# A change to a kernel

A Trainium2 kernel in raw Bass. Each change is traced through the code before it is run; then its result is given, and at the end why.

## The inputs

From the reference program:

~~~python
D_MODEL = 1024
BATCH = 1
SEQ = 512
DEPTH = 1
N_HEADS = 16
HEAD_DIM = D_MODEL // N_HEADS
N_MIXERS = 2
CHUNK = 64
LEFT_CHUNKS = 8
BAND = (LEFT_CHUNKS + 1) * CHUNK
REL_CLIP = 128
N_REL = (CHUNK - 1) + REL_CLIP + 1
Q_BLOCK = 128
D_FF = int(math.ceil(D_MODEL * 8 / 3 / 256) * 256)
N_A_LAYERS = (DEPTH + N_MIXERS - 1) // N_MIXERS
RMS_EPS = 1e-6
N_BRANCH = 4
BRANCH_WIDTH = 512
EPS = 1e-6
GM_GROUPS = 4
GM_CHUNK = 128
GM_GROUP_DIM = BRANCH_WIDTH // GM_GROUPS
DSA_HEADS = 4
DSA_HEAD_DIM = BRANCH_WIDTH // DSA_HEADS
DSA_LATENT = 128
IDX_HEADS = 4
IDX_DIM = 64
TOPK_MAX = 256
CONV_WIDTH = 3
FOX_HEADS = 4
FOX_HEAD_DIM = BRANCH_WIDTH // FOX_HEADS
W = BRANCH_WIDTH
IN_SPLITS = (
    W, W, W,
    W, DSA_LATENT, IDX_HEADS * IDX_DIM, IDX_DIM, IDX_HEADS, W,
    W, W, W, W,
    W, W, W, FOX_HEADS, W,
    N_BRANCH * D_MODEL,
)
IN_WIDTH = sum(IN_SPLITS)
_drawn_inputs = setup_inputs
def setup_inputs(seed=0):
    out = dict(first_inputs(seed))
    for name, value in second_inputs(seed + 1).items():
        if name != "x":
            out[name + "_2"] = value
    return out
def setup_inputs(seed=0):
    import zlib
    import numpy as np
    out = dict(_drawn_inputs(seed))
    spreads = {}
    factors = {'g_post_mix': 3.314,
     'g_pre_ffn': 3.199,
     'g_post_ffn': 4.819,
     'norm_g_2': 4.023,
     'gm_ln_g_2': 28.183,
     'gm_ln_b_2': 64.0,
     'gm_b_s_2': 6.193,
     'dsa_kv_g_2': 22.882,
     'dsa_w_uk_2': 4.159,
     'fox_b_f_2': 50.424}
    for name, (base, spread) in spreads.items():
        noise = np.random.default_rng([zlib.crc32(name.encode()), seed]).standard_normal(out[name].shape)
        drawn = base * np.exp(spread * noise) if base else spread * noise
        out[name] = __import__('jax').numpy.asarray(drawn.astype(out[name].dtype))
    for name, factor in factors.items():
        out[name] = (out[name] * factor).astype(out[name].dtype)
    return out
~~~

## The kernel

This version passes the check below. Parts that the changes do not touch are left out, as marked.

~~~python
from contextlib import ExitStack
import numpy as np
import concourse.bass as bass
from concourse import mybir
F32 = mybir.dt.float32
F32R = mybir.dt.float32r
ACT = mybir.ActivationFunctionType
ALU = mybir.AluOpType
AX_X = mybir.AxisListType.X
P = 128
S = 512
TT = S // P
D = 1024
# ... lines 14 to 25 left out
W = 512
# ... lines 27 to 54 left out
PRODUCTS = 7
# ... lines 56 to 59 left out
X, V, Z, Y = range(4)
# ... lines 61 to 72 left out
ROW_LEFT = ("a11", "a12", "s1", "s4", "s2", "s3", "a22")
ROW_BANK = (X, V, Z, Z, X, X, X)
GROUPS = [f"down{b}" for b in range(N_DOWN)] + [f"quad{f}" for f in range(len(GATE_QUADS))] + ["out"]
OUT_OPERANDS = ("21", "sum4", "11", "sum1", "sum2", "pair", "22")
OUT_LEFT = {"a12": (0, 0), "a22": (0, ST), "a11": (KW, 0), "s1": (KW, ST), "s2": (0, 0), "s3": (0, ST), "s4": (KW, 0)}
OUT_BANK = (Z, Y, X, V, X, X, V)
OUT_AHEAD, OUT_RING = (0, 1, 3), (2, 4, 5, 6)
OUT_TILES = (2, 3, 0, 1)
AHEAD_AT = (3, 5)
# ... lines 82 to 91 stand in the diff
           9: [("s3", 0)], 10: [("s3", 1)], 11: [("s3", 2)]}
DOWN_ORDER = [(b, r) for b in range(N_DOWN) for r in range(2)]
DOWN_LAST = [(0, 0), (0, 1), (1, 0), (2, 0), (1, 1), (2, 1)]
def plan():
    first, use, done, n, e, open_blocks = {}, {}, [], 0, 0, 0
    def add(name, blocks, uses):
# ... lines 98 to 123 left out
    for j in range(PRODUCTS):
        order = DOWN_LAST if j == PRODUCTS - 1 else DOWN_ORDER
        done += [("down_full", 2 * N_DOWN * j + order.index((b, 1)) + 1) for b in range(N_DOWN)]
# ... lines 127 to 136 left out
    for half in range(2):
        add(f"branch_{ORDER[0]}{half}", 1, 4)
    for br, f in GATE_QUADS.items():
# ... lines 140 to 142 left out
        for half in range(2 if f >= 2 else 0):
            add(f"branch_{br}{half}", 1, 4)
# ... lines 145 to 150 left out
def places():
    slot, loads, at, summed, blocks, ordinary, count = {}, {}, {}, {}, 0, 0, [0] * 5
    strassen = {}
    for g, name in enumerate(GROUPS):
        if name.startswith("down"):
            for j, part in enumerate(ROW_OPERANDS):
                strassen[FIRST["down"] + N_DOWN * j + g - GROUPS.index("down0")] = g, part
# ... lines 158 to 169 left out
    while b < N_OPERANDS:
# ... lines 171 to 180 left out
        if b in strassen:
# ... lines 182 to 186 left out
            if part in SUMS:
                summed[b] = len(SUMS) * g + SUMS.index(part)
# ... lines 189 to 196 left out
    for j in OUT_AHEAD:
        g, part = GROUPS.index("out"), OUT_OPERANDS[j]
        if part in SUMS:
            summed["ahead", j] = len(SUMS) * g + SUMS.index(part)
# ... lines 201 to 217 left out
NORMS = [("pre0", t) for t in range(TT)]
# ... lines 219 to 223 left out
NORMS += [("ln", t) for t in range(TT)] + [("c", t) for t in range(TT)] + [("final", t) for t in OUT_TILES]
# ... lines 225 to 227 left out
for _name, _t in NORMS:
    if _name == "final":
        SQUARES += {2: [("finala", 0), ("finala", 1), ("finala", 2), ("finalb", 2)], 3: [("finala", 3), ("finalb", 3)]}.get(_t, [("finalb", _t)])
# ... lines 231 to 238 left out
SQUARES.append(("finalc", OUT_TILES[-1]))
SCOL = {n: i for i, n in enumerate(SQUARES)}
def build(nc, dram, out):
    ctx = ExitStack()
    with ctx:
# ... lines 244 to 250 left out
        with nc.sbuf_tensor("xT_f32", [P, 2, KD, S], F32) as xT_f32:
# ... lines 252 to 256 left out
        g_post = sb("g_post", [P, D])
# ... lines 258 to 319 left out
        left_raw["s2"], left_raw["s4"], left_raw["s3"] = left_raw["a11"], left_raw["a12"], left_raw["s1"]
# ... lines 321 to 350 left out
        wukT = g_post[:, 0:S].rearrange("p (a b) -> p a b", b=P)
        wuv = g_post[:, S:2 * S].rearrange("p (a b) -> p a b", b=P)
# ... lines 353 to 362 left out
        pair = (slice(0, HD), slice(HD, P))
        mT_hi, mT_lo = act_hi[:, 0:KD, :], act_lo[:, 0:KD, :]
        merged_at = {"a12": merged[:, 0:KW, 0:ST], "a22": merged[:, 0:KW, ST:S], "a11": merged[:, KW:KD, 0:ST], "a21": merged[:, KW:KD, ST:S]}
        out_x = xT_f32[:, 0, :, :].rearrange("p c s -> p (c s)").rearrange("p (t d) -> p t d", d=D)
        out_m = [view(12040, D), view(8192, D), view(2048, D), view(3072, D)]
# ... lines 368 to 386 left out
        first_rounded, first_rest = sem("first_rounded"), sem("first_rest")
# ... lines 388 to 393 left out
        x2_spilled, x2_loaded, aconst_loaded, out_stored = sem("x2_spilled"), sem("x2_loaded"), sem("aconst_loaded"), sem("out_stored")
# ... lines 395 to 400 left out
        xpose_done, xT_rounded, xT_split = sem("xpose_done"), sem("xT_rounded"), sem("xT_split")
# ... lines 402 to 426 left out
        merged_rounded, merged_split = sem("merged_rounded"), sem("merged_split")
        ahead_loaded = [sem(f"ahead_loaded{i}") for i in range(len(OUT_AHEAD))]
        ahead_rounded, ahead_split = sem("ahead_rounded"), sem("ahead_split")
        pool_gained = sem("pool_gained")
        out_left, out_full, out_added = sem("out_left"), sem("out_full"), sem("out_added")
# ... lines 432 to 434 left out
        out_gained, out_a_ready, out_b_ready = sem("out_gained"), sem("out_a_ready"), sem("out_b_ready")
# ... lines 436 to 449 left out
        def columns_of(b):
            if FIRST["up0"] <= b < FIRST["a_v"]:
                chunks = KW
                if b >= FIRST["down"]:
                    lo, hi = DOWN_CHUNKS[(b - FIRST["down"]) % N_DOWN]
                    chunks = hi - lo
                return [slice(0, 2 * W), slice(2 * W, W * chunks)]
# ... lines 457 to 464 stand in the diff
        def left_count(name, p):
            return KW + 2 * (list(OUT_LEFT).index(name) - 2) + p + 1
        def last_add(t, half):
            return max(n for n, (_, _, *place) in enumerate(OUT_ADDS) if place == [t, half]) + 1
        def step(steps, n):
            for _ in range(n):
# ... lines 471 to 476 left out
        def part_columns(i):
            return slice(BLK // PARTS * i, BLK // PARTS * (i + 1))
        stream = dram["weights"]
        out_rows = out.rearrange("(t p) d -> p t d", p=P)
        pre_use = {"pre0": 0, "pre1": 1, "pre2": 2}
        def half_at(name, t, j):
            return FIRST_HALVES.index((t, j)) if name == "pre0" else 2 * (TT * pre_use[name] + t) + j
        halves = ("post1", "post2", "final")
# ... lines 485 to 495 left out
        def _(sp):
# ... lines 497 to 519 left out
            out_tok = out_rows
            sp.dma_start(x_sb[:, 0, :], x_tok[:, 0, :]).then_inc(x_tile[0], 16)
            def first_block(b):
                for h, what in ((0, w_half[b]), (1, w_loaded[b])):
                    part = slice(BLK // 2 * h, BLK // 2 * h + BLK // 2)
# ... lines 525 to 531 left out
            sp.dma_start(g_post[:, :], dram["g_post_mix"].partition_broadcast(P)).then_inc(gpost_loaded, 16)
# ... lines 533 to 557 left out
            sp.dma_start(g_post[:, :], dram["g_post_ffn"].partition_broadcast(P)).then_inc(gpost_loaded, 16)
# ... lines 559 to 565 left out
            sp.dma_start(g_post[:, 0:W], dram["ln_g"].partition_broadcast(P)).then_inc(gpost_loaded, 16)
            sp.dma_start(g_post[:, W:2 * W], dram["ln_b"].partition_broadcast(P)).then_inc(gpost_loaded, 16)
# ... lines 568 to 587 left out
            sp.dma_start(g_post[:, :], dram["final_g"].partition_broadcast(P)).then_inc(gpost_loaded, 16)
# ... lines 589 to 604 left out
            loads(quad + 2, quad + 3)
            sp.wait_ge(bank_full, USE["branch_c1"] + KW)
            load_ahead(1)
            loads(quad + 3, FIRST["out"] + 1)
            sp.wait_ge(quad_full, 2 * PRODUCTS * len(QUADS))
            load_ahead(2)
# ... lines 611 to 620 stand in the diff
            nc.gpsimd.memset(ident[:, :], 0.0).then_inc(ident_made, 1)
            nc.gpsimd.memset(cmask[:, :], 0.0).then_inc(masks_made, 1)
            pool.wait_ge(ident_made, 1)
            nc.gpsimd.affine_select(out=ident[:, :], in_=ident[:, :], compare_op=ALU.not_equal, fill=1.0, base=0,
                                    pattern=[[-1, P]], channel_multiplier=1).then_inc(ident_made, 1)
            pool.wait_ge(masks_made, 2)
# ... lines 627 to 635 left out
            def root(name, t):
                n = NCOL[name, t]
                pool.wait_ge(var_done, n + 1)
                nc.gpsimd.tensor_tensor(rstd[:, n:n + 1], var[:, n:n + 1], minus_half[:, :], ALU.pow).then_inc(rstd_done, 1)
# ... lines 640 to 721 left out
                pool.wait_ge(score_added, IDX_H * t)
                nc.gpsimd.affine_select(out=sel[t][:, P * t:P * (t + 1)], in_=sel[t][:, P * t:P * (t + 1)], compare_op=ALU.is_ge,
                                        fill=ACAUSAL, base=0, pattern=[[-1, P]], channel_multiplier=1).then_inc(score_masked, 1)
            step(weight_sums, 8 * len(GROUPS))
            pool.wait_ge(chain_summed, 16 * 6 * len(GROUPS))
# ... lines 727 to 740 stand in the diff
            def split_parts(b):
                if b >= N_OPERANDS:
                    return
                if b >= RING:
                    if b in LOADS:
# ... lines 746 to 753 left out
                for i, cols in enumerate(columns_of(b)):
# ... lines 755 to 760 left out
                    nc.scalar.activation(w_hi[SPLIT_AT[b]][:, cols], w_raw[SLOT[b]][:, cols], ACT.Copy)\
# ... lines 762 to 774 left out
            def round_xT(name, t, js=(0, 1)):
                for j in js:
                    q = half_at(name, t, j)
                    act.wait_ge(xpose_done, q + 1)
                    nc.scalar.activation(xT_hi[:, 4 * j:4 * j + 4, P * t:P * t + P], xp[q % 4][:, :].rearrange("p (c s) -> p c s", s=P),
                                         ACT.Copy).then_inc(xT_rounded, 1)
# ... lines 781 to 843 left out
            def bias_load(h):
                if h < HEADS:
                    if h >= 4:
                        act.wait_ge(s_ready, TT * (h - 3))
                    for rows, cols in ((slice(CHUNK, P), slice(0, BIAS_W)), (slice(0, CHUNK), slice(0, BIAS_W - CHUNK))):
                        act.dma_start(biases[h % 4][rows, cols], dram["bias"][h, rows, cols]).then_inc(bias_loaded[h % 4], 16)
            def first_squares(t):
                act.wait_ge(x_tile[t], 16)
                sum_squares("pre0", t, x_sb[:, t, :])
            def round_first(t):
                act.wait_ge(cols_made, 1)
                act.wait_ge(xpose_done, half_at("pre0", t, 0) + 1)
                for c in range(KW):
                    nc.scalar.activation(xT_hi[:, c, P * t:P * t + P], xp[half_at("pre0", t, 0)][:, P * c:P * c + P], ACT.Copy,
                                         scale=g_cols[:, c:c + 1]).then_inc(first_rounded if c < KW - 1 else xT_rounded, 1)
            act.dma_start(g_rows, dram["g_first"].rearrange("(a b) -> a b", b=P)[0:KW, :]).then_inc(rows_loaded, 16)
            parts = split_parts(0)
            first_squares(0)
            first_squares(1)
            step(parts, 3)
# ... lines 864 to 867 left out
            round_xT("pre0", 0, (1,))
            step(parts, 2)
            round_xT("pre0", 1, (1,))
            first_squares(3)
            round_xT("pre0", 2)
            round_xT("pre0", 3)
# ... lines 874 to 923 left out
            def round_up_form(n):
                act.wait_ge(up_made, FORMS.index(n) + 1)
                nc.scalar.activation(up_form_hi[n], up_form_raw[n], ACT.Copy).then_inc(up_rounded, 1)
            def round_left(j, b):
# ... lines 928 to 932 left out
                else:
                    act.wait_ge(left_made, LEFT_MADE.index((name, b)) + 1)
# ... lines 935 to 1094 left out
            for j in range(KW):
                e = USE["a_uz"] + 2 * j
                step(small, sum(map(len, SMALL_AT[j])) - (KW if j == 0 else 0))
# ... lines 1098 to 1150 left out
            for half in range(2):
                b = FIRST[f"branch_{ORDER[0]}{half}"]
                for c in range(KW):
                    read_out(merged[:, KW * half + c, :], USE[f"branch_{ORDER[0]}{half}"] + c)
# ... lines 1155 to 1163 left out
            def split_ahead(i):
                act.wait_ge(ahead_loaded[i], 16)
                for n in range(PARTS):
                    cols = part_columns(n)
                    nc.scalar.activation(w_hi[AHEAD_SLOT + i][:, cols], w_raw[AHEAD_RAW + i][:, cols], ACT.Copy).then_inc(ahead_rounded, 1)
            def gate_quad(br):
# ... lines 1170 to 1180 left out
                for i in range(PRODUCTS):
# ... lines 1182 to 1207 left out
                    if br == ORDER[-1] and i in AHEAD_AT:
                        split_ahead(AHEAD_AT.index(i))
# ... lines 1210 to 1238 left out
            def round_left(name):
                for p in range(2):
# ... lines 1241 to 1244 left out
                    else:
                        act.wait_ge(out_left, 2 * (list(OUT_LEFT).index(name) - 3) + p + 1)
                        if name != "s1":
                            act.wait_ge(out_full, {"s2": 2, "s3": 4, "s4": 6}[name])
                        raw = merged_at[{"s1": "a21", "s2": "a11", "s3": "a21", "s4": "a12"}[name]]
                    nc.scalar.activation(mT_hi[:, chunks, tok], raw[:, 2 * p:2 * p + 2, :], ACT.Copy, scale=-1.0 if name == "s2" else 1.0)\
                        .then_inc(merged_rounded, 1)
# ... lines 1252 to 1268 stand in the diff
            split(FIRST["out"] + 1)
            round_left("s2")
            split(FIRST["out"] + 2)
            round_left("s3")
            round_left("s4")
            split(FIRST["out"] + 3)
            for t in range(2):
                squares_out("finala", t, last_add(t, 0), left)
# ... lines 1277 to 1288 stand in the diff
                if b >= N_OPERANDS:
                    return
                for i, cols in enumerate(columns_of(b)):
                    if (b, i) == (0, 1):
                        continue
                    if (b, i) == (0, 2):
# ... lines 1295 to 1297 left out
                    nc.vector.tensor_tensor(w_lo[SPLIT_AT[b]][:, cols], w_raw[SLOT[b]][:, cols], w_hi[SPLIT_AT[b]][:, cols].bitcast(F32),
# ... lines 1299 to 1302 left out
            def begin_variance(name, t):
                n, first = NCOL[name, t], SCOL[name + "a", t]
                dve.wait_ge(sumsq_done, first + 1)
                nc.vector.tensor_scalar(var[:, n:n + 1], sumsq[:, first:first + 1], 1.0 / D, EPS, ALU.mult, ALU.add).then_inc(var_begun, 1)
            def variance(name, t, width):
                n = NCOL[name, t]
                if name in halves:
                    second = SCOL[name + "b", t]
                    dve.wait_ge(sumsq_done, second + 1)
                    dve.wait_ge(var_begun, TT * halves.index(name) + t + 1)
                    nc.vector.scalar_tensor_tensor(out=var[:, n:n + 1], in0=sumsq[:, second:second + 1], scalar=1.0 / width, in1=var[:, n:n + 1],
                                                   op0=ALU.mult, op1=ALU.add).then_inc(var_done, 1)
                else:
                    only = SCOL[name, t]
                    dve.wait_ge(sumsq_done, only + 1)
                    nc.vector.tensor_scalar(var[:, n:n + 1], sumsq[:, only:only + 1], 1.0 / width, EPS, ALU.mult, ALU.add).then_inc(var_done, 1)
            def scale_rows(out_, in_, name, t, other, op=ALU.mult):
                n = NCOL[name, t]
                dve.wait_ge(rstd_done, n + 1)
                return nc.vector.scalar_tensor_tensor(out=out_, in0=in_, scalar=rstd[:, n:n + 1], in1=other, op0=ALU.mult, op1=op)
            def scale_first(t, h):
                part = slice(W * h, W * h + W)
                if t < 2 and h == 0:
                    n = NCOL["pre0", t]
                    dve.wait_ge(rstd_done, n + 1)
                    nc.vector.tensor_scalar(xn[:, t, part], x_sb[:, t, part], rstd[:, n:n + 1], None, ALU.mult).then_inc(xn_done, 1)
                    return
                if t >= 2:
                    dve.wait_ge(xpose_done, half_at("pre0", t - 2, h) + 1)
                dve.wait_ge(first_gain, 16)
                scale_rows(xn[:, t % 2, part], x_sb[:, t, part], "pre0", t, g_first[:, part]).then_inc(xn_done, 1)
            def round_first(t):
                dve.wait_ge(xpose_done, half_at("pre0", t, 0) + 1)
                for c in range(KW):
                    nc.vector.tensor_scalar(xT_hi[:, c, P * t:P * t + P], xp[half_at("pre0", t, 0)][:, P * c:P * c + P], g_cols[:, c:c + 1], None,
                                            ALU.mult).then_inc(first_rounded if c < KW - 1 else xT_rounded, 1)
            def split_first(t):
                tok = slice(P * t, P * t + P)
                dve.wait_ge(xT_rounded, half_at("pre0", t, 0) + 1)
                for c in range(KW):
                    nc.vector.scalar_tensor_tensor(out=xT_lo[:, c, tok], in0=xp[half_at("pre0", t, 0)][:, P * c:P * c + P], scalar=g_cols[:, c:c + 1],
                                                   in1=xT_hi[:, c, tok].bitcast(F32), op0=ALU.mult, op1=ALU.subtract)\
# ... lines 1345 to 1351 left out
            def split_xT(name, t, js=(0, 1)):
                for j in js:
                    q = half_at(name, t, j)
                    dve.wait_ge(xT_rounded, q + 1)
                    part = (slice(None), slice(4 * j, 4 * j + 4), slice(P * t, P * t + P))
# ... lines 1357 to 1390 left out
            def attention(lo, hi, o_done, o_done_early=None):
                for i in range(lo, hi + 7):
# ... lines 1393 to 1395 left out
                    if i < hi:
# ... lines 1397 to 1418 left out
                        if kind == "dsa":
                            nc.vector.scalar_tensor_tensor(out=s, in0=sc[i % 2][:, 0:nk], scalar=BD ** -0.5,
                                                           in1=cmask[:, :] if t == 0 else sel[t], op0=ALU.mult,
# ... lines 1422 to 1426 left out
                    if lo <= i - 1 < hi:
# ... lines 1428 to 1432 left out
                        nc.vector.tensor_scalar(s_ring[:, u % 4, 0:nk], s_ring[:, u % 4, 0:nk], rinv[:, u % 4:u % 4 + 1], None,
                                                ALU.mult).then_inc(pn_ready, 1)
                    if o_done_early and lo <= i - 5 < hi:
                        o_done_early(i - 5)
                    yield
            dve.wait_ge(rows_turned, 1)
            nc.vector.tensor_copy(g_cols, tp[:, 0:KW]).then_inc(cols_made, 1)
# ... lines 1440 to 1448 stand in the diff
            step(parts, 1)
            split_first(1)
            scale_first(1, 1)
            step(parts, 2)
            variance("pre0", 2, D)
            split_xT("pre0", 0, (1,))
            split_xT("pre0", 1, (1,))
            scale_first(2, 0)
            scale_first(2, 1)
            variance("pre0", 3, D)
            scale_first(3, 0)
            scale_first(3, 1)
            split_xT("pre0", 2)
            split(1)
            split_xT("pre0", 3)
# ... lines 1464 to 1470 left out
            def queries_split(i):
                e, q = USE[f"qk{i}"] + 1, q_st[i % 2]
                for c in range(2):
                    dve.wait_ge(q_rounded, 2 * i + c + 1)
                    nc.vector.scalar_tensor_tensor(out=q[pair[1 - c], c, :], in0=bank[e % 4][pair[c], :], scalar=HD ** -0.5,
                                                   in1=q[pair[c], c, :].bitcast(F32), op0=ALU.mult, op1=ALU.subtract)\
# ... lines 1477 to 1497 left out
            def gain_wo(h, t):
# ... lines 1499 to 1501 left out
                part = slice(W * h, W * h + W)
                nc.vector.tensor_tensor(m_sb[:, t, part], bank[e % 4][:, :], g_post[:, part], ALU.mult).then_inc(bank_free[e % 4], 1)
# ... lines 1504 to 1514 left out
            def form(n, raw_of, stepped, made, steps_done):
                raw = raw_of[n]
                def combine(in0, in1, op, last=False):
# ... lines 1518 to 1521 left out
                    if last:
                        ins.then_inc(made, 1)
                        dve.wait_ge(made, FORMS.index(n) + 1)
# ... lines 1525 to 1529 left out
                if plus in raw_of:
                    combine(raw_of[plus], x_part[minus][0], (ALU.mult, ALU.subtract))
# ... lines 1532 to 1539 left out
            def split_up_form(n):
                dve.wait_ge(up_rounded, FORMS.index(n) + 1)
                nc.vector.tensor_tensor(up_form_lo[n], up_form_raw[n], up_form_hi[n].bitcast(F32), ALU.subtract).then_inc(up_split, 1)
            def gated_plain(c):
# ... lines 1544 to 1546 left out
                nc.vector.tensor_tensor(hidden[:, c, :], silu_plain[:, c, :], bank[(e + 1) % 4][:, :], ALU.mult).then_inc(bank_free[(e + 1) % 4], 1)
                dve.wait_ge(*freed(e + 1))
            def split_left(j, b):
# ... lines 1550 to 1552 left out
                if name == "s2":
                    nc.vector.scalar_tensor_tensor(out=place[0], in0=place[1], scalar=-1.0, in1=place[2], op0=ALU.mult, op1=ALU.subtract).then_inc(lhs_split, 1)
                else:
                    nc.vector.tensor_tensor(*place, ALU.subtract).then_inc(lhs_split, 1)
            def make_left(name, b):
                plus, minus, op, place = {"s1": ("a22", "a21", ALU.subtract, "a21"), "s2": ("s1", "a11", ALU.add, "a11"),
                                          "s4": ("s2", "a12", ALU.subtract, "a12"), "s3": ("s2", "a22", ALU.subtract, "a21")}[name]
# ... lines 1560 to 1562 left out
                if name == "s2":
                    dve.wait_ge(left_made, LEFT_MADE.index(("s1", b)) + 1)
# ... lines 1565 to 1567 left out
                if name == "s3":
# ... lines 1569 to 1575 left out
            def gated_quad(q, tok, silu, other):
                for h in range(2):
                    c = PLAIN + KW * q + 2 * h
                    place = hidden[:, c:c + 2, ST * tok:ST * tok + ST]
                    ins = nc.vector.tensor_tensor(place, place if silu is None else silu[:, h, :].rearrange("p (m s) -> p m s", s=ST),
                                                  other[:, h, :].rearrange("p (m s) -> p m s", s=ST), ALU.mult)
# ... lines 1582 to 1645 left out
            def gain_down(t, half, out_, in_, negative):
                dve.wait_ge(gpost_loaded, 32)
                if t < 2 or half:
                    dve.wait_ge(down_added, {0: 1, 1: 3}[half] + t if t < 2 else 3 + t)
                dve.wait_ge(sumsq_done, SCOL["post2" + ("ab" if t < 2 else "ba")[half], t] + 1)
                gain = g_post[:, W * half:W * half + W]
                if negative:
                    return nc.vector.scalar_tensor_tensor(out=out_, in0=in_, scalar=-1.0, in1=gain, op0=ALU.mult, op1=ALU.mult).then_inc(gained, 1)
                return nc.vector.tensor_tensor(out_, in_, gain, ALU.mult)
# ... lines 1655 to 1663 left out
            for n in range(N_DOWN * PRODUCTS):
# ... lines 1665 to 1674 left out
                for name, piece in MAKE_AT.get(n, ()):
# ... lines 1676 to 1717 left out
            for t in range(TT):
# ... lines 1719 to 1721 left out
                nc.vector.tensor_scalar(mean[:, t:t + 1], mean[:, t:t + 1], 1.0 / W, None, ALU.mult).then_inc(mean_ready, 1)
# ... lines 1723 to 1728 left out
            for t in range(TT):
                e = USE["cwf"] + t
                dve.wait_ge(c_copied, t + 1)
                nc.vector.tensor_scalar(wi[:, t, :], bank[e % 4][:, P + IDX_D:P + IDX_D + IDX_H], IDX_H ** -0.5, None, ALU.mult).then_inc(wi_ready, 1)
# ... lines 1733 to 1737 left out
            nc.vector.scalar_tensor_tensor(out=fna[:, :, :], in0=fb[:, :, :], scalar=-1.0, in1=fb[:, :, :], op0=ALU.mult, op1=ALU.min).then_inc(f_abs, 1)
# ... lines 1739 to 1744 left out
            for t in range(TT):
                scale_rows(av[:, t, :], av[:, t, :], "ln", t, g_post[:, 0:W]).then_inc(ln_scaled, 1)
                dve.wait_ge(ln_scaled, t + 1)
                nc.vector.tensor_tensor(av[:, t, :], av[:, t, :], g_post[:, W:2 * W], ALU.add).then_inc(ln_done, 1)
# ... lines 1749 to 1766 left out
            def small_products():
                dve.wait_ge(wi_ready, TT)
                for t in range(1, TT):
                    for h in range(IDX_H):
# ... lines 1771 to 1773 left out
                        if h == 0:
                            ins = nc.vector.tensor_scalar(sel[t], r, wi[:, t, h:h + 1], None, ALU.mult)
                        else:
                            dve.wait_ge(score_added, j)
                            ins = nc.vector.scalar_tensor_tensor(out=sel[t], in0=r, scalar=wi[:, t, h:h + 1], in1=sel[t], op0=ALU.mult, op1=ALU.add)
# ... lines 1779 to 1784 left out
            for j in range(KW):
                e = USE["a_uz"] + 2 * j
                step(small, sum(map(len, SMALL_AT[j])) - (KW + 2 if j == 0 else 0))
                dve.wait_ge(prep_free, PREP_MIX + j + 1 + (j == KW - 1))
                dve.wait_ge(bank_full, e + 1)
                nc.vector.tensor_tensor(a_mix[:, j, :], a_mix[:, j, :], bank[e % 4][:, :], ALU.mult).then_inc(bank_free[e % 4], 1)
# ... lines 1791 to 1794 left out
                nc.vector.tensor_tensor(a_y[:, j % 2, :], a_mix[:, j, :], a_sz[:, j % 2, :], ALU.mult).then_inc(y_ready["a"], 1)
                split_y("a", j, a_y[:, j % 2, :])
                split(FIRST["a_uz"] + j + 2)
            def selection():
                n = 0
                for t in range(1, TT):
                    dve.wait_ge(score_masked, t)
                    for r in range(TOPK // 8):
# ... lines 1803 to 1808 left out
                        if r == TOPK // 8 - 1:
                            nc.vector.tensor_scalar(sel[t], sel[t], TAKEN, NEG, ALU.not_equal, ALU.mult).then_inc(topk_step, 1)
# ... lines 1811 to 1817 left out
            def fox_out(u):
                if u % TT == TT - 1:
# ... lines 1820 to 1824 left out
                    nc.vector.tensor_tensor(sz[:, h, :], ob[:, :], sz[:, h, :], ALU.mult).then_inc(o_free, 1)
# ... lines 1826 to 1831 left out
            def convolution():
                def gate(j):
# ... lines 1834 to 1836 left out
                    nc.vector.tensor_tensor(c_acc, c_acc, bank[(e + 2) % 4][:, :], ALU.mult).then_inc(bank_free[(e + 2) % 4], 1)
# ... lines 1838 to 1840 left out
                    nc.vector.tensor_tensor(c_acc, c_acc, c_sz, ALU.mult).then_inc(y_ready["c"], 1)
# ... lines 1842 to 1845 left out
                for j in range(KW):
# ... lines 1847 to 1853 left out
                    nc.vector.tensor_tensor(c_y[:, 2:2 + S], c_y[:, 2:2 + S], bank[(e + 1) % 4][:, :], ALU.mult).then_inc(bank_free[(e + 1) % 4], 1)
# ... lines 1855 to 1858 left out
                    nc.vector.tensor_scalar(c_acc, c_y[:, 0:S], convw[:, j, 0:1], None, ALU.mult).then_inc(conv_step, 1)
                    yield
                    for i in (1, 2):
                        dve.wait_ge(conv_step, 3 * j + i)
                        nc.vector.scalar_tensor_tensor(out=c_acc, in0=c_y[:, i:i + S], scalar=convw[:, j, i:i + 1], in1=c_acc, op0=ALU.mult,
# ... lines 1864 to 1876 left out
            def split_form(n):
                dve.wait_ge(form_rounded, FORMS.index(n) + 1)
# ... lines 1879 to 1885 left out
            def dsa_out(u):
                if u % TT == TT - 1:
# ... lines 1888 to 1892 left out
                    nc.vector.tensor_tensor(sz[:, h, :], ob[:, :], sz[:, h, :], ALU.mult).then_inc(o_free, 1)
            dsa = attention(U_DSA, N_UNITS, dsa_out)
            def split_ahead(i):
                for n in range(PARTS):
                    cols = part_columns(n)
                    dve.wait_ge(ahead_rounded, PARTS * i + n + 1)
                    nc.vector.tensor_tensor(w_lo[AHEAD_SLOT + i][:, cols], w_raw[AHEAD_RAW + i][:, cols], w_hi[AHEAD_SLOT + i][:, cols].bitcast(F32),
                                            ALU.subtract).then_inc(ahead_split, 1)
            def gate_quad(br):
# ... lines 1902 to 1909 left out
                def gate_first_branch(first, tok, what, count):
                    for h, place in enumerate(quarter(1, first, tok)):
# ... lines 1912 to 1915 left out
                        nc.vector.tensor_tensor(part, part, place, ALU.mult).then_inc(gate_add, 1)
                for i in range(PRODUCTS):
# ... lines 1918 to 1935 left out
                    if br == ORDER[-1] and i in AHEAD_AT:
                        split_ahead(AHEAD_AT.index(i))
# ... lines 1938 to 1951 left out
                for j in range(KD):
                    half, c = j // 4, j % 4
                    e = USE[f"branch_{br}{half}"] + c
                    dve.wait_ge(sig_done, sigmoids(f) + (5 + c // 2 if half == 0 else 4))
                    if half:
# ... lines 1957 to 1959 left out
                    nc.vector.tensor_tensor(sig, sig, bank[e % 4][:, :], ALU.mult).then_inc(bank_free[e % 4], 1)
                    dve.wait_ge(*freed(e))
                    nc.vector.tensor_tensor(merged[:, j, :], merged[:, j, :], sig, ALU.add).then_inc(gate_add, 1)
                    if j == KW - 1:
                        if br == ORDER[-1]:
                            for i in range(KW):
                                dve.wait_ge(merged_rounded, i + 1)
                                nc.vector.tensor_tensor(mT_lo[:, i, :], merged[:, i, :], mT_hi[:, i, :].bitcast(F32), ALU.subtract).then_inc(merged_split, 1)
# ... lines 1968 to 1970 left out
            def split_left(name):
                for p in range(2):
                    chunks, tok = out_left_piece(name, p)
                    raw = merged_at[{"a11": "a11", "s1": "a21", "s2": "a11", "s3": "a21", "s4": "a12"}[name]][:, 2 * p:2 * p + 2, :]
                    hi, lo = mT_hi[:, chunks, tok].bitcast(F32), mT_lo[:, chunks, tok]
                    dve.wait_ge(merged_rounded, left_count(name, p))
                    if name == "s2":
                        nc.vector.scalar_tensor_tensor(out=lo, in0=raw, scalar=-1.0, in1=hi, op0=ALU.mult, op1=ALU.subtract).then_inc(merged_split, 1)
                    else:
                        nc.vector.tensor_tensor(lo, raw, hi, ALU.subtract).then_inc(merged_split, 1)
            def make_left(name):
                plus, minus, op, place, ready = {"s1": ("a22", "a21", ALU.subtract, "a21", None), "s2": ("a21", "a11", ALU.add, "a11", "a11"),
                                                 "s3": ("a11", "a22", ALU.subtract, "a21", "s1"), "s4": ("a11", "a12", ALU.subtract, "a12", None)}[name]
                for p in range(2):
                    chunks = slice(2 * p, 2 * p + 2)
                    if name == "s1":
                        dve.wait_ge(gate_add, KD * (N_BRANCH - 1) + KW + 2 * p + 2)
                    else:
                        dve.wait_ge(out_left, 2 * ("s2", "s3", "s4").index(name) + p + 1 - (2 if name == "s4" else 0))
                    if name == "s4":
                        dve.wait_ge(merged_split, KW)
                    if ready:
                        dve.wait_ge(merged_split, left_count(ready, p))
                    nc.vector.tensor_tensor(merged_at[place][:, chunks, :], merged_at[plus][:, chunks, :], merged_at[minus][:, chunks, :], op)\
                        .then_inc(out_left, 1)
            def add_out(n):
                j, r, t, half = OUT_ADDS[n]
                cols, source = slice(W * half, W * half + W), out_bank[OUT_BANK[j]][r % 2][:, :]
                if (j, r) in ((PRODUCTS - 1, 1), (PRODUCTS - 1, 2)):
                    cols, source = slice(W + W // 2 * (r - 1), W + W // 2 * r), out_bank[Z][r - 1][:, 0:W // 2]
                same = [o for o in range(n) if OUT_ADDS[o][2:] == (t, half)]
                if same:
                    dve.wait_ge(out_added, same[-1] + 1)
                dve.wait_ge(out_full, 2 * j + r + 1)
                nc.vector.tensor_tensor(out_x[:, t, cols], out_x[:, t, cols], source, ALU.subtract if half else ALU.add).then_inc(out_added, 1)
            def gain_out(t, half):
                cols = slice(W * half, W * half + W)
                dve.wait_ge(gpost_loaded, 16 * 5)
                dve.wait_ge(out_added, last_add(t, half))
                nc.vector.tensor_tensor(out_m[t][:, cols], out_x[:, t, cols], g_post[:, cols], ALU.mult).then_inc(out_gained, 1)
            def norm_out(t, half):
                cols = slice(W * half, W * half + W)
                dve.wait_ge(gpost_loaded, 16 * 5)
                dve.wait_ge(out_added, last_add(t, half))
                scale_rows(out_m[t][:, cols], out_x[:, t, cols], "final", t, g_post[:, cols]).then_inc(out_b_ready, 1)
# ... lines 2016 to 2030 left out
            make_left("s3")
            make_left("s4")
            split_left("s3")
# ... lines 2034 to 2042 left out
            begin_variance("final", 0)
            begin_variance("final", 1)
            add_out(11)
            add_out(12)
            gain_out(2, 0)
            gain_out(2, 1)
            add_out(13)
            add_out(14)
            begin_variance("final", 2)
            variance("final", 2, D)
            add_out(15)
            begin_variance("final", 3)
            variance("final", 3, D)
            def variance_last(name, signal):
                n, k = NCOL["final", OUT_TILES[-1]], SCOL[name, OUT_TILES[-1]]
                dve.wait_ge(sumsq_done, k + 1)
                dve.wait_ge(var_begun, TT * len(halves) + (signal is var_done))
                nc.vector.scalar_tensor_tensor(out=var[:, n:n + 1], in0=sumsq[:, k:k + 1], scalar=1.0 / D, in1=var[:, n:n + 1],
                                               op0=ALU.mult, op1=ALU.add).then_inc(signal, 1)
            add_out(16)
            norm_out(3, 0)
# ... lines 2064 to 2072 stand in the diff
            def product(ps, hi_l, lo_l, hi_r, lo_r, first, last, onto=False):
                nc.tensor.matmul(ps, hi_l, hi_r, start=first, stop=False, skip_group_check=onto)
                nc.tensor.matmul(ps, hi_l, lo_r, start=False, stop=False, skip_group_check=onto)
                return nc.tensor.matmul(ps, lo_l, hi_r, start=False, stop=last, skip_group_check=onto)
            def open_bank(e):
                if e >= 4:
# ... lines 2079 to 2085 left out
            def feature_chunk(b, e, c, kc, rhs_hi, rhs_lo, tok=slice(0, S), full=True, steps=None, at=(), arriving=False):
                for k in range(kc):
                    if arriving and k * PARTS % kc < PARTS:
                        pe.wait_ge(w_split, PARTS * b + k * PARTS // kc + 1)
                    w = slice(BLK // kc * k + P * c, BLK // kc * k + P * c + P)
# ... lines 2091 to 2100 left out
            def token_major(first, e, counts, wid, lhs_hi, lhs_lo, before=None, after=None, order=None, rest_last={}):
                blocks = first if isinstance(first, tuple) else tuple(range(first, first + len(counts)))
                total = sum(counts)
                for i, t, *some in order or [(i, t) for i in range(len(counts)) for t in range(TT)]:
# ... lines 2105 to 2110 left out
                    for k in ks:
# ... lines 2112 to 2114 left out
                        w = slice(at, at + wid)
                        tok = slice(P * t, P * t + P)
# ... lines 2117 to 2136 left out
            def transpose_tile(name, t, js=(0, 1)):
                for j in js:
                    q = half_at(name, t, j)
                    pe.wait_ge(xn_done, q + 1 if name == "pre0" else TT * (pre_use[name] + 1) + t + 1)
# ... lines 2141 to 2152 left out
            def first_products():
                begun = set()
                def high(i, t, ks=range(KW)):
                    if i or t >= 2:
                        pe.wait_ge(xT_rounded, half_at("pre0", t, i) + 1)
                    for k in ks:
                        if not i and t < 2:
                            pe.wait_ge(*((first_rounded, (KW - 1) * t + k + 1) if k < KW - 1 else (xT_rounded, half_at("pre0", t, 0) + 1)))
# ... lines 2161 to 2164 left out
                        tok = slice(P * t, P * t + P)
                        nc.tensor.matmul(bank[t][:, :], xT_hi[:, KW * i + k, tok], w_hi[i][:, part_columns(k)], start=t not in begun, stop=False)
                        begun.add(t)
                def rest_of_x(i, t, ks=range(KW)):
                    if i or t >= 2:
                        pe.wait_ge(xT_split, half_at("pre0", t, i) + 1)
                    for k in ks:
                        if not i and t < 2:
                            pe.wait_ge(*((first_rest, (KW - 1) * t + k + 1) if k < KW - 1 else (xT_split, half_at("pre0", t, 0) + 1)))
                        tok = slice(P * t, P * t + P)
                        nc.tensor.matmul(bank[t][:, :], xT_lo[:, KW * i + k, tok], w_hi[i][:, part_columns(k)], start=False, stop=False)
                def rest_of_w(i, t):
                    for k in range(KW):
# ... lines 2178 to 2181 left out
                        tok = slice(P * t, P * t + P)
# ... lines 2183 to 2189 left out
                transpose_tile("pre0", 1, (0,))
# ... lines 2191 to 2196 left out
                transpose_tile("pre0", 0, (1,))
                transpose_tile("pre0", 1, (1,))
# ... lines 2199 to 2202 left out
                transpose_tile("pre0", 2)
# ... lines 2204 to 2206 left out
                transpose_tile("pre0", 3)
# ... lines 2208 to 2265 left out
            transpose_tile("pre0", 0, (0,))
# ... lines 2267 to 2269 left out
            def mha_operands(h, t):
# ... lines 2271 to 2277 left out
                tok, keys = slice(P * t, P * t + P), slice(0, P * (t + 1))
# ... lines 2279 to 2310 left out
            for half in range(2):
                tok = slice(S // 2 * half, S // 2 * half + S // 2)
                for i in range(2):
                    b, e = FIRST["gu"] + i, USE["gu"] + 2 * i
                    if half == 0:
# ... lines 2316 to 2319 left out
                    for c in range(2):
                        if half == 0:
                            open_bank(e + c)
                        at = ((), (((3,), (0,))[c]))[i] if half == 0 else ()
                        feature_chunk(b, e + c, c, KD, xT_hi, xT_lo, tok, full=half == 1, steps=last_tiles, at=at,
                                      arriving=half == 0 and c == 0)
# ... lines 2326 to 2341 left out
            def up_quad(q):
                for i, name in enumerate(COLUMN_X):
                    where, o = COLUMN_BANK[i], FIRST[f"up{q}"] + i
                    opens = where not in COLUMN_BANK[:i]
                    if name in FORMS:
                        pe.wait_ge(up_split, FORMS.index(name) + 1)
# ... lines 2348 to 2364 left out
            for j in range(PRODUCTS):
                opens, order = ROW_BANK[j] not in ROW_BANK[:j], DOWN_LAST if j == PRODUCTS - 1 else DOWN_ORDER
                for b, r in order:
# ... lines 2368 to 2372 left out
                    for k in range(lo, hi):
                        if r == 0:
                            pe.wait_ge(w_split, PARTS * o + k - lo + 1)
                        tok, cols = slice(P * r, P * r + P), slice(W * (k - lo), W * (k - lo) + W)
                        last = product(place[:, :], left_hi[j % 2][:, k, tok], left_lo[j % 2][:, k, tok], w_hi[SPLIT_AT[o]][:, cols], w_lo[SPLIT_AT[o]][:, cols],
# ... lines 2378 to 2381 left out
            def tile_ready(i, t, ks):
                pe.wait_ge(xT_rounded if (i, t) == (0, TT - 1) else xT_split, half_at("pre2", t, i) + 1)
            token_major(FIRST["a_v"], USE["a_v"], (4, 4), W, xT_hi, xT_lo, tile_ready,
                        transposes_at("pre2", {(1, 1, 0): 2, (1, 2, 2): 3}),
                        ((0, 0), (0, 1), (1, 0), (1, 1), (0, 2), (1, 2), (0, 3), (1, 3)),
                        {(0, TT - 1): lambda: pe.wait_ge(xT_split, half_at("pre2", TT - 1, 0) + 1)})
            token_major(FIRST["cwf"], USE["cwf"], (KD,), P + IDX_D + IDX_H + BH, xT_hi, xT_lo)
            feature_major(FIRST["qi"], USE["qi"], 2, KD, xT_hi, xT_lo)
            def small_products():
# ... lines 2391 to 2415 left out
                for t in range(1, TT):
                    for h in range(IDX_H):
                        n = PREP_IDX + IDX_H * (t - 1) + h
                        pe.wait_ge(prep_free, n - 1)
                        tok, keys = slice(P * t, P * t + P), slice(0, P * (t + 1))
# ... lines 2421 to 2447 left out
            for j in range(KW):
                feature_major(FIRST["a_uz"] + j, USE["a_uz"] + 2 * j, 2, KD, xT_hi, xT_lo, small, SMALL_AT[j])
# ... lines 2450 to 2466 left out
            def branch(br, hi, lo):
                for half in range(2):
                    feature_major(FIRST[f"branch_{br}{half}"], USE[f"branch_{br}{half}"], 4, KW, hi, lo)
# ... lines 2470 to 2507 left out
            def gate_quad(br):
                f = GATE_QUADS[br]
                b = FIRST[f"quad{f}"]
                for i, name in enumerate(GATE_X):
                    o = b + i
                    if name in FORMS:
                        pe.wait_ge(form_split, FORMS.index(name) + 1)
# ... lines 2515 to 2542 left out
            def out_bank_ready(j, r):
# ... lines 2544 to 2551 left out
                if j >= 4:
                    pe.wait_ge(out_added, {(4, 0): 5, (4, 1): 6, (5, 0): 9, (5, 1): 10, (6, 0): 7, (6, 1): 2}[j, r])
            for j, name in enumerate(OUT_LEFT):
                opens = OUT_BANK[j] not in OUT_BANK[:j]
                k0, tok0 = OUT_LEFT[name]
                for r in range(2):
                    tok = slice(tok0 + P * r, tok0 + P * r + P)
                    out_bank_ready(j, r)
                    final = (j, r) == (PRODUCTS - 1, 1)
                    for part in range(2 if final else 1):
                        place = out_bank[Z][part][:, 0:W // 2] if final else out_bank[OUT_BANK[j]][r][:, :]
                        for k in range(KW):
                            at = W * k + W // 2 * part
                            cols = slice(at, at + (W // 2 if final else W))
                            if j in OUT_AHEAD:
                                where = AHEAD_SLOT + OUT_AHEAD.index(j)
                                if r == 0:
                                    pe.wait_ge(ahead_split, PARTS * OUT_AHEAD.index(j) + k + 1)
# ... lines 2570 to 2574 left out
                            if j == 0 and r == 0:
                                pe.wait_ge(merged_split, k + 1)
                            if j >= 2 and r == 0 and k % 2 == 0:
                                pe.wait_ge(merged_split, left_count(name, k // 2))
# ... lines 2579 to 2582 left out
    part = w[rows][:, cols].reshape(-1, P, len(cols)).transpose(1, 0, 2)
# ... lines 2584 to 2587 left out
def weight_stream(a):
# ... lines 2589 to 2592 left out
    def token_blocks(w, rows, cols, step=4):
# ... lines 2594 to 2615 left out
    def cols(*names):
# ... lines 2617 to 2633 left out
        for half in range(2):
# ... lines 2635 to 2676 left out
~~~

## The check

Each version is built for the chip and then run in the instruction-level simulator with its race detector on. The run must end, and the outputs must be finite and agree with the reference within bounds. A version can fail by a data race, a semaphore race, a deadlock, NaN or inf, wrong values, a read of memory that it has not written, or a refusal by the build. The simulator fills memory that was never written with NaN and refuses most reads of bytes that still belong to an earlier tile. The race detector takes semaphore waits and drains, with what follows from them, as order. Queue order serves between TensorE's matmuls and transposes, except in the row-tile case below; on another engine it does not order a compute instruction's write after an earlier compute instruction's read, whatever the distance. It also counts as data races, when nothing orders them, two engines on one PSUM bank and 32-partition quadrant, reads included; two matmuls from different row tiles of one tiling mode into one bank and quadrant; and two Pool instructions in which different Q7 cores both read or both write the same 16 partitions, the cores being counted from each operand's start partition. A wait on an engine's compute instruction covers its earlier compute instructions. Most reads of SBUF or PSUM bytes last written under another tensor's name are refused, padding included.

## Change 1, to the kernel above

~~~diff
--- before.py
+++ after.py
@@ -82,10 +82,10 @@
 OUT_ADDS = [(0, 0, 0, 0), (0, 1, 1, 0), (1, 0, 2, 0), (1, 1, 3, 0), (2, 0, 0, 0), (2, 1, 1, 0), (3, 0, 2, 1), (3, 1, 3, 1), (4, 0, 0, 1),
             (4, 1, 1, 1), (3, 1, 1, 1), (5, 0, 2, 0), (5, 0, 2, 1), (5, 1, 3, 0), (5, 1, 3, 1), (6, 0, 0, 1), (6, 1, 1, 1), (6, 2, 1, 1)]
 OUT_GAINS = [(2, 0), (2, 1)]
-OUT_POOL_GAINS = [(0, 0), (1, 0)]
+OUT_POOL_GAINS = [(0, 0), (1, 0), (3, 1)]
 MHA_AT, MHA_FIRST_AT, PAIR_AT, ONE_AT = (1, 3, 5, 7), (3, 5, 7), (0, 4), (0,)
 TAIL_AT = (1, 3, 5, 6, 8, 9, 11, 12, 14, 15), (1, 2, 4, 5, 7, 8)
-SMALL_AT = (((1, 3, 4, 6, 7), (1, 3, 5, 7)), ((0, 3, 6), (0, 4)), ((0, 4), (0, 4)), ((), ()))
+SMALL_AT = (((1, 3, 4, 6, 7), (1, 3, 6, 7)), ((0, 3, 6), (0, 4)), ((0, 4), (0, 4)), ((), ()))
 SUMS_FROM = 8
 LEFT_MADE = [("s1", 0), ("s2", 0), ("s1", 1), ("s2", 1), ("s1", 2), ("s2", 2), ("s4", 0), ("s4", 1), ("s4", 2), ("s3", 0), ("s3", 1), ("s3", 2)]
 MAKE_AT = {1: [("s1", 1), ("s2", 1)], 2: [("s1", 2)], 3: [("s2", 2)], 4: [("s4", 0)], 5: [("s4", 1)], 7: [("s4", 2)],
@@ -457,8 +457,6 @@
             return [slice(BLK // PARTS * i, BLK // PARTS * (i + 1)) for i in range(PARTS)]
         def pieces(b):
             return slice(*DOWN_CHUNKS[b])
-        def out_cut(t):
-            return {OUT_TILES[0]: D, OUT_TILES[1]: 0}.get(t, W)
         def out_left_piece(name, p):
             k, tok = OUT_LEFT[name]
             return slice(k + 2 * p, k + 2 * p + 2), slice(tok, tok + ST)
@@ -611,10 +609,13 @@
             sp.wait_ge(x2_spilled, 16)
             sp.dma_start(out_x, x2_tok).then_inc(x2_loaded, 16)
             loads(FIRST["out"] + 1, N_OPERANDS)
-            for t, pieces_done in zip(OUT_TILES[1:], (2, 3, 4)):
-                sp.wait_ge(out_b_ready, pieces_done)
-                sp.dma_start(out_tok[:, t, out_cut(t):D], out_m[t][:, out_cut(t):D]).then_inc(out_stored, 16)
-            sp.wait_ge(out_stored, 16 * 2 * len(OUT_TILES[1:]))
+            sp.wait_ge(out_b_ready, 1)
+            sp.wait_ge(out_a_ready, 2)
+            sp.dma_start(out_tok[:, 3, :], out_m[3][:, :]).then_inc(out_stored, 16)
+            for t in range(2):
+                sp.wait_ge(out_b_ready, t + 2)
+                sp.dma_start(out_tok[:, t, W:D], out_m[t][:, W:D]).then_inc(out_stored, 16)
+            sp.wait_ge(out_stored, 16 * 6)
         @block.gpsimd
         def _(pool):
             nc.gpsimd.memset(minus_half[:, :], -0.5).then_inc(masks_made, 1)
@@ -727,14 +728,17 @@
             pool.wait_ge(pair_summed, 16 * 2 * len(GROUPS))
             nc.gpsimd.drain()
             pool.wait_ge(gpost_loaded, 16 * 5)
-            for t in range(2):
-                if t == 0:
-                    pool.wait_ge(out_added, last_add(0, 0))
-                    pool.wait_ge(merged_split, left_count("s3", 1))
-                else:
-                    pool.wait_ge(out_gained, OUT_GAINS.index((2, 1)) + 1)
-                nc.gpsimd.tensor_tensor(out_m[t][:, 0:W], out_x[:, t, 0:W], g_post[:, 0:W], ALU.mult).then_inc(pool_gained, 1)
-            for t in OUT_TILES:
+            def gain_out(t, half):
+                cols = slice(W * half, W * half + W)
+                pool.wait_ge(out_added, last_add(t, half))
+                nc.gpsimd.tensor_tensor(out_m[t][:, cols], out_x[:, t, cols], g_post[:, cols], ALU.mult).then_inc(pool_gained, 1)
+            pool.wait_ge(merged_split, left_count("s3", 1))
+            gain_out(0, 0)
+            pool.wait_ge(out_gained, OUT_GAINS.index((2, 1)) + 1)
+            gain_out(1, 0)
+            root("final", 2)
+            gain_out(3, 1)
+            for t in OUT_TILES[1:]:
                 root("final", t)
         @block.scalar
         def _(act):
@@ -1252,17 +1256,17 @@
             def squares_out(name, t, n, cols):
                 act.wait_ge(out_added, n)
                 sum_squares(name, t, out_x[:, t, cols], out_junk[:, 0:cols.stop - cols.start])
-            def scale_out(i, t):
+            def scale_out(i, t, part=slice(0, W)):
                 n = NCOL["final", t]
                 act.wait_ge(rstd_done, n + 1)
-                if t < 2:
-                    act.wait_ge(pool_gained, OUT_POOL_GAINS.index((t, 0)) + 1)
+                if t == OUT_TILES[0]:
+                    act.wait_ge(out_gained, OUT_GAINS.index((t, 1)) + 1)
                 else:
-                    act.wait_ge(out_gained, OUT_GAINS.index((t, 1)) + 1)
-                part = slice(0, out_cut(t))
+                    act.wait_ge(pool_gained, OUT_POOL_GAINS.index((t, part.start // W)) + 1)
                 nc.scalar.activation(out_m[t][:, part], out_m[t][:, part], ACT.Copy, scale=rstd[:, n:n + 1]).then_inc(out_a_ready, 1)
-                act.wait_ge(out_a_ready, i + 1)
-                act.dma_start(out_rows[:, t, part], out_m[t][:, part]).then_inc(out_stored, 16)
+                if (t, part) != (OUT_TILES[1], right):
+                    act.wait_ge(out_a_ready, i + 1)
+                    act.dma_start(out_rows[:, t, part], out_m[t][:, part]).then_inc(out_stored, 16)
             left, right = slice(0, W), slice(W, D)
             round_left("a11")
             round_left("s1")
@@ -1277,12 +1281,13 @@
             for t in (2, 3):
                 squares_out("finala", t, last_add(t, 0), left)
                 squares_out("finalb", t, last_add(t, 1), right)
-            scale_out(0, 2)
+            scale_out(0, 2, slice(0, D))
             squares_out("finalb", 0, last_add(0, 1), right)
             squares_out("finalb", 1, last_add(1, 1) - 1, slice(W, W + W // 2))
+            scale_out(1, 3, right)
             squares_out("finalc", 1, last_add(1, 1), slice(W + W // 2, D))
-            scale_out(1, 0)
-            scale_out(2, 1)
+            scale_out(2, 0)
+            scale_out(3, 1)
         @block.vector
         def _(dve):
             def split_parts(b):
@@ -1440,9 +1445,9 @@
             variance("pre0", 0, D)
             scale_first(0, 0)
             variance("pre0", 1, D)
+            scale_first(1, 0)
             dve.wait_ge(cols_made, 1)
             round_first(0)
-            scale_first(1, 0)
             parts = split_parts(0)
             split_first(0)
             scale_first(0, 1)
@@ -2064,9 +2069,8 @@
             variance("final", 0, D)
             add_out(17)
             variance_last("finalb", var_begun)
-            norm_out(3, 1)
+            norm_out(0, 1)
             variance_last("finalc", var_done)
-            norm_out(0, 1)
             norm_out(1, 1)
         @block.tensor
         def _(pe):
~~~

### Trace

1. Hunks in order.
 - `OUT_POOL_GAINS` gains `(3, 1)`. `SMALL_AT[0][1]` goes from `(1, 3, 5, 7)` to `(1, 3, 6, 7)`.
 - `out_cut` is removed.
 - SP tail: one whole-row store of tile 3, then the right halves of tiles 0 and 1. Semaphores `out_b_ready`, `out_a_ready`, `out_stored`.
 - Pool tail: a local `gain_out`; gains (0,0), (1,0), then `root("final", 2)`, gain (3,1), then the roots of 3, 0, 1.
 - ACT `scale_out` takes a `part`; a new call `scale_out(1, 3, right)`; later indices shift.
 - DVE start: `scale_first(1, 0)` moves ahead of `round_first(0)`.
 - DVE tail: `norm_out(3, 1)` goes; `norm_out(0, 1)` moves before `variance_last("finalc", var_done)`.

2. `SMALL_AT`. ACT and DVE use only `sum(map(len, SMALL_AT[j]))`. For j=0 this is 5+4=9 before and after, so DVE still steps 9-6=3 and ACT 9-4=5. On PE one step of the generator `small` moves from k=5 to k=6 of the second chunk. Could a matmul in between need that step? The matmuls at k=5 and k=6 belong to one open bank, and their operands come from `xT` and the split block, not from the small products. The step is issued a few matmuls later in the same chunk, and the last step is still at k=7. No cycle arises from the printed lines; the body of `feature_major` is left out.

3. DVE start. `scale_first(1, 0)` takes the branch `t < 2 and h == 0`: it waits `rstd_done` for ("pre0",1) and writes `xn[:, 1, 0:512]`, with no `g_cols`. Its variance is issued just before it. The squares come from ACT's `first_squares(1)`, which stands before any ACT rounding and waits `x_tile[1]`. Pool's `root` waits `var_done`. Does any of these need DVE's `round_first(0)`? In the printed lines, none does. The `xn_done` order stays (0,0), (1,0), (0,1), (1,1), so the PE counts hold. The `cols_made` wait still precedes `round_first(0)`, the first DVE reader of `g_cols`. What moved is an independent instruction.

4. Add counts, by hand from `OUT_ADDS`: `last_add(0,0)`=5, (1,0)=6, (2,0)=12, (2,1)=13, (3,0)=14, (3,1)=15, (0,1)=16, (1,1)=18. Only DVE increments `out_added`, in index order.

5. Pool gains. First: `merged_split` of s3, then `out_added` >= 5. Second: `out_gained` >= 2 and `out_added` >= 6. Then `root("final", 2)` on `var_done`. Third: `out_added` >= 15, and the product goes to `out_m[3][:, 512:1024]`. `pool_gained` becomes 1, 2, 3, matching the indices of (0,0), (1,0), (3,1). The source `out_x[:, 3, 512:1024]` is added to by entries 7 and 14 only, so 15 is the count after the last. `g_post` holds the final gain by `pool.wait_ge(gpost_loaded, 16 * 5)`. Both inputs and the output are in SBUF, and the Trainium skill only bars GpSimd from PSUM.

6. Does the earlier write to `out_m[3]`'s right half meet an old tenant? It was written by DVE after add 17; now it may be written after add 14. `out_m[3]` is `view(3072, D)`, right beside `out_m[2]` at `view(2048, D)`; the lines defining `view` are left out. Before this Pool write, `out_gained` >= 2 has been met. It follows DVE's `make_left("s4")` and `split_left("s3")`, and these waited on ACT's `merged_rounded` for s3 in turn. If the view lies over `merged`, columns 3072 to 4095 are chunks 6 and 7, which are a11/a21 pieces: s3's split and s4's make are their last printed readers, both covered. `merged_split`, waited directly, covers s3 too. PE reads `mT_hi`/`mT_lo`, not `merged`. ACT's `out_junk` cannot sit there: `finalc` wrote it around `norm_out(3, 1)` in the passing code, with nothing between them. No conflict appears, though the base of the view remains unseen.

7. `var_done` and roots. `NORMS` puts final in order 2, 3, 0, 1. DVE runs variance 2, 3, 0, then finalc for tile 1. Pool roots run 2, 3, 0, 1, so `rstd_done` increments keep the `NCOL` order. Between roots 2 and 3 Pool waits only for `out_added` 15, which is add 14, issued on DVE before variance 2. That wait is already met.

8. ACT tail. `scale_out(0, 2, slice(0, D))`: `t == OUT_TILES[0]`, waits `out_gained` 2, scales all 1024 columns, `out_a_ready`=1, stores. Then finalb 0 and finalb 1 (17 adds). `scale_out(1, 3, right)`: `part.start // W` = 1, index 2, `pool_gained` >= 3; `rstd_done` for tile 3; `out_a_ready`=2; no store. Then finalc (18 adds). `scale_out(2, 0)`: index 0, `pool_gained` >= 1, `out_a_ready`=3. `scale_out(3, 1)`: `pool_gained` >= 2, `out_a_ready`=4. The waits `i + 1` equal these counts. `right` is bound in the enclosing function before any call. The squares order finala 0, 1, 2, finalb 2, finala 3, finalb 3, finalb 0, finalb 1, finalc matches `SQUARES`.

9. Is there a cycle at the end? DVE: `variance("final", 0)` needs finalb 0, which ACT reaches after `scale_out(0, 2)`; that needs root 2, available from variance 2. Add 17 waits only PE and an earlier add. `variance_last("finalb", var_begun)` needs finalb 1, which stands before `scale_out(1, 3, right)`. `norm_out(0, 1)` needs root 0, from variance 0 already issued. finalc on ACT needs root 3 and pool gain 3, both fed by DVE instructions before add 15, and 18 adds, which precede `norm_out(0, 1)`. `variance_last("finalc", var_done)` waits `var_begun` 13, raised by the finalb call from 12. Root 1 then frees `norm_out(1, 1)` and `scale_out(3, 1)`. Every edge points backward.

10. SP stores. `out_b_ready`: `norm_out(3, 0)`=1, (0,1)=2, (1,1)=3. SP waits 1 together with `out_a_ready` 2, then stores tile 3: left half by DVE, right half by ACT. Next it waits 2 for tile 0's right half and 3 for tile 1's. ACT stores all of tile 2 and the left halves of 0 and 1. Every output column is written once. `out_stored` gets 3 + 3 stores, 96, and the sole printed wait is `16 * 6`. Each of the other counters has one incrementing engine, so no wait can be met by a different increment.

11. Values. Tile 3's right half becomes `(x*g)*rstd` in place of `(x*rstd)*g`, a rounding difference only. ACT's in-place scale follows Pool's write through `pool_gained` 3.

12. Weighing. The riskiest new access is Pool's early write of `out_m[3][:, 512:1024]`. `pool.wait_ge(out_gained, OUT_GAINS.index((2, 1)) + 1)` orders it after the printed s3 and s4 work, and `pool_gained` orders ACT after it. Counts, roots and stores agree, and no cycle was found. The forecast is a pass, with the hidden base of `view` as the remaining doubt.

Verdict before the run: it passes the check (chance of passing: 88 in 100).

### Result

The version failed with a semaphore race.

~~~text
SemaphoreRace: Activation (I-756) increments semaphore 111:first_rounded from 3 to 4 and is not ordered after PE (I-6504)'s wait for it >= 2, which can be met by DVE (I-3057) (incremented it to 2) and also by this update: on hardware the wait may pass after either.
~~~

## Trying a fix

DVE's `round_first(0)` raises `first_rounded` to 3 and then `xT_rounded` to 1; ACT's `round_first`, likely called for tile 1, adds 4 to 6 and then raises `xT_rounded` again. PE's wait for 2 counts DVE's second increment. Formerly `scale_first(1, 0)` followed `round_first(0)`, so its `xn_done` increment, through PE's transpose and ACT's `xpose_done` wait, placed ACT after DVE's rounding. Moving that call ahead cut this chain: ACT's 3-to-4 increment follows neither PE's wait nor the counted one. ACT must follow all of DVE's tile 0 increments. `xT_rounded` has the same slip, so waiting for its earlier count, `half_at("pre0", 1, 0)`, likely 1, covers both semaphores and keeps the moved call.

~~~diff
--- before.py
+++ after.py
@@ -858,4 +858,5 @@
                 act.wait_ge(cols_made, 1)
                 act.wait_ge(xpose_done, half_at("pre0", t, 0) + 1)
+                act.wait_ge(xT_rounded, half_at("pre0", t, 0))
                 for c in range(KW):
                     nc.scalar.activation(xT_hi[:, c, P * t:P * t + P], xp[half_at("pre0", t, 0)][:, P * c:P * c + P], ACT.Copy,
~~~

DVE's last tile 0 increment is its `xT_rounded` one, so the new wait orders ACT after all four. DVE reaches it with the squares and the first transpose alone, both ahead of ACT's rounding, so no cycle appears. The count rests on the left-out `FIRST_HALVES` and call lines. The changed tail has not yet been reached by a run, and the base of `view` stays unseen; a hidden second fault there is the main doubt. Chance of passing: 83 in 100.

The patched version passed the check.

The run confirms that ordering ACT behind DVE's tile 0 rounding removes the race; the patched version was not run on a chip. It cures the fault and keeps the moved call. ACT's rounding of tile 1, with what ACT issues after it, can no longer overlap DVE's rounding of tile 0. The left-out call and `FIRST_HALVES` were guessed. "the squares and the first transpose alone" is false: DVE also waits for Pool's `rstd_done` and for `rows_turned`. No increment of `first_rest` is printed, so which engine raises it cannot be read here. No hunk was tested alone.

## Why change 1 failed

An increment that a wait did not count, but by which it could also be met, is safe only when ordered after the wait or after the increments it counted; the message states the unsafe case. Before the change, issue order on DVE and the chain from `xn_done` to `xpose_done` protected these lines. A chip could be harmed: the Trainium skill's page "Trainium Architecture — The Big Picture" says engines are ordered only through semaphores, so PE could multiply by an unwritten chunk of `xT_hi`.

The trace in hindsight. Step 3 went wrong. It asked whether `scale_first(1, 0)` needs `round_first(0)` and ended "What moved is an independent instruction." It did not ask who relied on the rounding being issued before the `xn_done` increment. The printed code shows it: both ACT and DVE define a `round_first` ending in `.then_inc(first_rounded if c < KW - 1 else xT_rounded, 1)`, and PE's `high` counts one total over tiles 0 and 1.

Step 10's "Each of the other counters has one incrementing engine" holds for the tail counters it speaks of; the same question was never put to the start. The counts in steps 4, 5 and 8 hold up on recount, and the patched version, with the same tail, passed.

Step 9 has one false clause: root 3 is fed by `variance("final", 3)`, which DVE issues after `add_out(15)`, not before it. It still precedes `norm_out(0, 1)`, so no cycle follows.

Step 6 says that both `make_left("s4")` and `split_left("s3")` waited on `merged_rounded` for s3. Only `split_left("s3")` does; `make_left("s4")` waits on `out_left` and `merged_split`. Pool's `out_gained` wait still follows both on DVE, so the order that the step needs holds.

To carry over. When an instruction is moved ahead of another on one engine, follow its increment to every engine that waits on it, directly or through others. Check whether the overtaken instruction raises a semaphore that such an engine also raises. If it does, that engine's increment must still come after the wait that it could meet, or after the increments which that wait counts. Check too whether such an engine touches data that the overtaken instruction reads or writes.
